# A change to a kernel

A Trainium2 kernel in Tile for eight cores. Each change is traced through the code before it is run; then its result is given, and at the end why.

## The inputs

From the reference program:

~~~python
D_MODEL = 1024
BATCH = 1
SEQ = 512
DEPTH = 1
D_RNN = D_MODEL // 2
N_RNN_BLOCKS = 8
RNN_BLOCK = D_RNN // N_RNN_BLOCKS
CONV_WIDTH = 4
CONV_LEFT = 2
LRU_C = 8.0
N_ATTN_HEADS = 8
HEAD_DIM = 64
D_ATTN = N_ATTN_HEADS * HEAD_DIM
DILATED_PATTERNS = ((128, 1), (512, 4), (2048, 16))
Q_BLOCK = 128
N_BUCKETS = 32
MAX_DISTANCE = 1024
D_MIX = D_RNN + D_ATTN
D_IN = 2 * D_RNN + 3 * D_ATTN
D_FF = 4 * D_MODEL
EPS = 1e-6
NEG_INF = -1e30
kernel_name = "hybrid_rglru_dilated_attn_block"
_drawn_inputs = setup_float32
def setup_float32(seed: int = 0) -> dict:
    key = jax.random.key(0)
    ks = jax.random.split(key, 24)
    f32 = jnp.float32
    def nrm(k, shape, s):
        return jax.random.normal(k, shape, f32) * s
    def gain(k, shape):
        return 1.0 + 0.02 * jax.random.normal(k, shape, f32)
    def lam(k):
        u = jax.random.uniform(k, (DEPTH, D_RNN), f32, minval=0.9, maxval=0.999)
        s = u ** (1.0 / LRU_C)
        return jnp.log(s) - jnp.log1p(-s)
    return {
        "x": jax.random.normal(ks[0], (BATCH, SEQ, D_MODEL), f32),
        "attn_norm_g": gain(ks[1], (DEPTH, D_MODEL)),
        "w_in": nrm(ks[2], (DEPTH, D_MODEL, D_IN), D_MODEL ** -0.5),
        "conv_w": nrm(ks[3], (DEPTH, CONV_WIDTH, D_RNN), CONV_WIDTH ** -0.5),
        "conv_b": nrm(ks[4], (DEPTH, D_RNN), 0.01),
        "lru_wa_fwd": nrm(ks[5], (DEPTH, N_RNN_BLOCKS, RNN_BLOCK, RNN_BLOCK), RNN_BLOCK ** -0.5),
        "lru_ba_fwd": nrm(ks[6], (DEPTH, D_RNN), 0.01),
        "lru_wx_fwd": nrm(ks[7], (DEPTH, N_RNN_BLOCKS, RNN_BLOCK, RNN_BLOCK), RNN_BLOCK ** -0.5),
        "lru_bx_fwd": nrm(ks[8], (DEPTH, D_RNN), 0.01),
        "lru_lam_fwd": lam(ks[9]),
        "lru_wa_bwd": nrm(ks[10], (DEPTH, N_RNN_BLOCKS, RNN_BLOCK, RNN_BLOCK), RNN_BLOCK ** -0.5),
        "lru_ba_bwd": nrm(ks[11], (DEPTH, D_RNN), 0.01),
        "lru_wx_bwd": nrm(ks[12], (DEPTH, N_RNN_BLOCKS, RNN_BLOCK, RNN_BLOCK), RNN_BLOCK ** -0.5),
        "lru_bx_bwd": nrm(ks[13], (DEPTH, D_RNN), 0.01),
        "lru_lam_bwd": lam(ks[14]),
        "rel_bias": nrm(ks[15], (N_BUCKETS, N_ATTN_HEADS), 0.5),
        "norm_rnn_g": gain(ks[16], (DEPTH, D_RNN)),
        "norm_attn_g": gain(ks[17], (DEPTH, D_ATTN)),
        "w_out": nrm(ks[18], (DEPTH, D_MIX, D_MODEL), D_MIX ** -0.5),
        "mlp_norm_g": gain(ks[19], (DEPTH, D_MODEL)),
        "w_up": nrm(ks[20], (DEPTH, D_MODEL, D_FF), D_MODEL ** -0.5),
        "w_down": nrm(ks[21], (DEPTH, D_FF, D_MODEL), D_FF ** -0.5),
        "final_norm_g": gain(ks[22], (D_MODEL,)),
    }
def setup_float32(seed=0):
    import zlib
    import numpy as np
    out = dict(_drawn_inputs(seed))
    spreads = {}
    factors = {'lru_ba_fwd': 41.056,
     'lru_bx_fwd': 31.713,
     'lru_ba_bwd': 41.651,
     'lru_bx_bwd': 30.773,
     'norm_rnn_g': 74.933,
     'norm_attn_g': 79.315,
     'mlp_norm_g': 14.172,
     'final_norm_g': 22.615}
    for name, (base, spread) in spreads.items():
        noise = np.random.default_rng([zlib.crc32(name.encode()), seed]).standard_normal(out[name].shape)
        drawn = base * np.exp(spread * noise) if base else spread * noise
        out[name] = __import__('jax').numpy.asarray(drawn.astype(out[name].dtype))
    for name, factor in factors.items():
        out[name] = (out[name] * factor).astype(out[name].dtype)
    return out
def setup_inputs():
    return {k: jnp.asarray(v).astype(jnp.bfloat16) for k, v in setup_float32(0).items()}
~~~

## The kernel

This version passes the check below.

~~~python
import math
from contextlib import ExitStack
import ml_dtypes
import numpy as np
from concourse import bass, mybir
from concourse.masks import make_identity
from concourse.libnrt import (
    CoreAddress,
    get_dma_mask_from_physical,
    logical_to_physical_core_id,
)
BF = mybir.dt.bfloat16
F32 = mybir.dt.float32
A = mybir.AluOpType
AF = mybir.ActivationFunctionType
GROUPS = [list(range(8))]
SEQ = 512
EPS = 1e-6
def input_shard_spec():
    eight = ("core_a", "core_b", "hbm")
    return {
        "conv_w": (None, None, eight),
        "conv_b": (None, eight),
        "lru_wa_fwd": (None, eight, None, None),
        "lru_wx_fwd": (None, eight, None, None),
        "lru_wa_bwd": (None, eight, None, None),
        "lru_wx_bwd": (None, eight, None, None),
        "lru_ba_fwd": (None, eight),
        "lru_bx_fwd": (None, eight),
        "lru_lam_fwd": (None, eight),
        "lru_ba_bwd": (None, eight),
        "lru_bx_bwd": (None, eight),
        "lru_lam_bwd": (None, eight),
        "rel_bias": (None, eight),
        "w_up": (None, None, "core_a"),
        "w_down": (None, None, "core_a"),
        "w_out": (None, None, "core_a"),
        "mlp_norm_g": (None, "core_a"),
        "final_norm_g": ("core_a",),
    }
def bucket_table():
    d = np.arange(1024, dtype=np.int64) - 511
    n = np.abs(d)
    nf = np.maximum(n, 1).astype(np.float32)
    large = 8 + (
        np.log(nf / np.float32(8)) / np.float32(math.log(1024 / 8)) * np.float32(8)
    ).astype(np.int32)
    large = np.minimum(large, 15)
    bucket = np.where(d > 0, 16, 0) + np.where(n < 8, n, large)
    table = np.zeros((35, 1024), np.float32)
    table[bucket, np.arange(1024)] = 1.0
    count = (
        (n <= 64).astype(np.int32)
        + ((n <= 256) & (d % 4 == 0)).astype(np.int32)
        + ((n <= 1024) & (d % 16 == 0)).astype(np.int32)
    )
    rest = np.where(count > 0, np.log(np.maximum(count, 1)), -1e30).astype(np.float32)
    for i in range(32, 35):
        table[i] = rest.astype(ml_dtypes.bfloat16).astype(np.float32)
        rest = np.where(count > 0, rest - table[i], 0.0).astype(np.float32)
    return (-table).astype(ml_dtypes.bfloat16)
def kernel(tc, ins, outs):
    nc = tc.nc
    E = mybir.EngineType
    with (
        tc.sbuf_pool(name="sb", bufs=1) as sb,
        tc.sbuf_pool(name="rot", bufs=2) as rot,
        tc.psum_pool(name="ps", bufs=1) as ps,
        tc.manual_schedule(engines={E.PE, E.Activation, E.DVE, E.SP}),
    ):
        body(tc, nc, ins, outs, sb, rot, ps)
def body(tc, nc, ins, outs, sb, rot, ps):
    out = outs[0]
    V, S, G, T = nc.vector, nc.scalar, nc.gpsimd, nc.tensor
    def bank(tag, shape, dtype=F32, bufs=1):
        return ps.tile(shape, dtype, tag=tag, name=tag, bufs=bufs)
    def bt(shape, dtype=F32):
        return bank("bt", shape, dtype, 2)
    def bg(shape, dtype=F32):
        return bank("bg", shape, dtype, 2)
    sync = mybir.DependencyInfo(mybir.DependencyClass.Sync, mybir.DependencyReason.DATA)
    def after(d, first):
        tc.add_manual_dep(d.ins, first.ins.name, sync, reason="order of the DMA queue")
    ident = sb.tile([128, 128], BF, name="ident")
    make_identity(nc, ident[:])
    x = sb.tile([128, 4, 1024], BF, name="x")
    xin = ins["x"][0].rearrange("(a p) d -> p a d", p=128)
    for e, a, n in ((nc.sync, 0, 1), (S, 1, 1), (S, 2, 2)):
        e.dma_start(out=x[:, a : a + n, :], in_=xin[:, a : a + n, :])
    pr = sb.tile([12, 128], BF, name="pr")
    prg = sb.tile([8, 128], BF, name="prg")
    S.dma_start(out=pr[1:5, 0:64], in_=ins["conv_w"][0])
    S.preload_act_table_set("natural_log_exp_and_others")
    relb = sb.tile([35, 1], BF, name="relb")
    V.memset(relb[32:35, :], 1.0)
    nc.sync.dma_start(out=relb[0:32, :], in_=ins["rel_bias"][:, :])
    table_d = nc.inline_tensor(bucket_table(), name="table_d")
    table = sb.tile([35, 1024], BF, name="table")
    nc.sync.dma_start(out=table[:], in_=table_d[:])
    nc.sync.dma_start(out=prg[:], in_=ins["attn_norm_g"][0].rearrange("(a b) -> a b", a=8))
    pid = nc.sync.partition_id()
    gpid = G.partition_id()
    win = sb.tile([128, 8, 5, 64], BF, name="win")
    w_in = ins["w_in"][0].rearrange("(k p) (b d) -> p b k d", p=128, b=5)
    for b in range(5):
        nc.sync.dma_start(out=win[:, :, b, :], in_=w_in[:, b, :, bass.ds(pid * 64, 64)])
    G.dma_start(out=pr[0:1, 0:64], in_=ins["conv_b"][:, :])
    for h, d in enumerate(("fwd", "bwd")):
        c = slice(64 * h, 64 * h + 64)
        G.dma_start(out=pr[5:6, c], in_=ins["lru_lam_" + d][:, :])
        G.dma_start(out=pr[6:7, c], in_=ins["lru_ba_" + d][:, :])
        G.dma_start(out=pr[7:8, c], in_=ins["lru_bx_" + d][:, :])
    G.dma_start(out=pr[8:12, :], in_=ins["mlp_norm_g"][0].rearrange("(a b) -> a b", a=4))
    gw = sb.tile([128, 2, 4], BF, name="gw")
    gwf = sb.tile([128, 2, 4], F32, name="gwf")
    for h, d in enumerate(("rnn", "attn")):
        G.dma_start(out=gw[:, h], in_=ins["norm_%s_g" % d][0].rearrange("(p q) -> p q", q=4))
    onesb = sb.tile([128, 128], BF, name="onesb")
    warm = sb.tile([128, 512], BF, name="warm")
    V.memset(warm[:], 0.0)
    V.memset(onesb[:], 1.0)
    wg = sb.tile([128, 2, 128], BF, name="wg")
    V.memset(wg[:], 0.0)
    eps = sb.tile([128, 1], F32, name="eps")
    V.memset(eps[:], EPS)
    lnhalf = sb.tile([128, 1], F32, name="lnhalf")
    V.memset(lnhalf[:], math.log(0.5))
    ones2 = sb.tile([128, 1], BF, name="ones2")
    V.memset(ones2[:], 1.0 / 512)
    diag = sb.tile([128, 5, 128], BF, name="diag")
    V.memset(diag[:], 0.0)
    xr = sb.tile([128, SEQ + 4], BF, name="xr")
    V.memset(xr[:, 0:2], 0.0)
    V.memset(xr[:, SEQ + 2 : SEQ + 4], 0.0)
    uup = sb.tile([128, 16, 128], BF, name="uup")
    fin = x[:].rearrange("p g (h d) -> p g h d", h=2)
    h2p = sb.tile([128, 4, 128], BF, name="h2p")
    s2p = sb.tile([128, 1], F32, name="s2p")
    tail = sb.tile([128, 8, 67], F32, name="tail")
    vv = sb.tile([128, 4, 128], BF, name="vv")
    V.memset(vv[:, :, 64:128], 1.0)
    vec = sb.tile([1, 1024], F32, name="vec")
    hank = sb.tile([128, 896], F32, name="hank")
    wo = sb.tile([128, 2, 4, 512], BF, name="wo")
    w_out = ins["w_out"][0].rearrange("(h p q) d -> h p q d", h=2, q=4)
    wup = sb.tile([128, 8, 2048], BF, name="wup")
    wdn = sb.tile([128, 32, 512], BF, name="wdn")
    xg = sb.tile([128, 512], BF, name="xg")
    def load_down(i):
        at = (pid // 4) * 2048 + 512 * i if i < 4 else (pid // 4) * -2048 + 512 * i
        return nc.sync.dma_start(
            out=wdn[:, 4 * i : 4 * i + 4],
            in_=ins["w_down"][0][bass.ds(at, 512), :].rearrange("(k p) f -> p k f", p=128),
        )
    def load_up(i):
        f, at = i % 4, (pid // 4) * 512 if i < 4 else (pid // 4) * -512 + 512
        return nc.sync.dma_start(
            out=wup[:, i // 4 * 4 : i // 4 * 4 + 4, 512 * f : 512 * f + 512],
            in_=ins["w_up"][0][bass.ds(at, 512), 512 * f : 512 * f + 512].rearrange(
                "(k p) f -> p k f", p=128
            ),
        )
    def heat(n, tag, cols=512):
        w = bank(tag, [128, 512], F32, 2 if tag in ("bt", "bg") else 1)
        for _ in range(n):
            T.matmul(w[:, 0:cols], warm[:, 0:128], warm[:, 0:cols], start=True, stop=True)
    def heat_on(tile):
        w = bank("b3", [128, 512])
        T.matmul(w[:, 0:128], tile[:, 0:128], tile[:, 0:128], start=True, stop=True)
    heat(5, "bg")
    xt = sb.tile([128, 8, SEQ], BF, name="xt", tag="xt")
    ss = sb.tile([128, 4], F32, name="ss")
    prs = bank("b4", [128, SEQ])
    junk = sb.tile([128, 1024], BF, name="junk", tag="junk")
    def turn(a):
        tp = bt([128, 8, 128], BF)
        for k in range(8):
            T.transpose(tp[:, k], x[:, a, 128 * k : 128 * k + 128], ident[:])
        t = slice(128 * a, 128 * a + 128)
        (S.copy if a % 2 else V.tensor_copy)(xt[:, :, t], tp[:])
    def square(a):
        if a < 2:
            V.tensor_tensor_reduce(
                junk[:], x[:, a], x[:, a], 1.0, 0.0, op0=A.mult, op1=A.add,
                accum_out=ss[:, a : a + 1],
            )
            return
        t = slice(128 * a, 128 * a + 128)
        g = bank("b%d" % a, [128, 128])
        for k in range(8):
            T.matmul(g[:], xt[:, k, t], xt[:, k, t], start=k == 0, stop=k == 7)
        V.tensor_tensor_reduce(
            junk[:, 0:128], g[:], ident[:], 1.0, 0.0, op0=A.mult, op1=A.add,
            accum_out=ss[:, a : a + 1],
        )
    def gain(e, b):
        e.tensor_tensor(
            win[:, :, b, :], win[:, :, b, :], gin[:].unsqueeze(2).to_broadcast([128, 8, 64]), op=A.mult
        )
    for h, d in enumerate(("fwd", "bwd")):
        s = slice(64 * h, 64 * h + 64)
        nc.sync.dma_start(out=wg[s, 0, s], in_=ins["lru_wa_" + d][0, 0])
        nc.sync.dma_start(out=wg[s, 1, s], in_=ins["lru_wx_" + d][0, 0])
    nc.sync.dma_start(out=wo[:, 0], in_=w_out[0])
    square(0)
    turn(0)
    turn(1)
    square(1)
    V.tensor_copy(pr[0:5, 64:128], pr[0:5, 0:64])
    rv = sb.tile([128, 4], F32, name="rv")
    rvh = sb.tile([128, 4], BF, name="rvh")
    rvl = sb.tile([128, 4], BF, name="rvl")
    dr = sb.tile([128, 2, 4, 128], BF, name="dr")
    def factor_in(a):
        S.activation(ss[:, a], ss[:, a], AF.Ln, bias=eps[:], scale=1.0 / 1024)
        S.activation(rvh[:, a], ss[:, a], AF.Exp, scale=-0.5)
        S.activation(rv[:, a], ss[:, a], AF.Exp, scale=-0.5)
    def low(a):
        V.tensor_tensor(rvl[:, a], rv[:, a], rvh[:, a], op=A.subtract)
    def spread(a, i):
        n = a.stop - a.start
        V.tensor_tensor(
            dr[:, i, a], ident[:].unsqueeze(1).to_broadcast([128, n, 128]),
            (rvh, rvl)[i][:, a].unsqueeze(2).to_broadcast([128, n, 128]), op=A.mult,
        )
    def tap(t):
        for e, h, u in ((0, slice(0, 64), t), (64, slice(64, 128), 4 - t)):
            w = pt[h, 1 + t : 2 + t]
            if t < 2:
                V.tensor_scalar(diag[h, u, :], ident[h, :], w, None, op0=A.mult)
            else:
                S.activation(diag[h, u, :], ident[h, :], AF.Copy, scale=w)
    factor_in(slice(0, 2))
    turn(2)
    turn(3)
    prt = bank("b1", [128, 8], BF)
    T.transpose(prt[:], prg[:], ident[0:8, 0:8])
    gin = sb.tile([128, 8], BF, name="gin")
    V.tensor_copy(gin[:], prt[:])
    gain(V, 0)
    gain(G, 1)
    pvs = []
    for i in range(2):
        pvs.append(bg([1, 512]))
        T.matmul(pvs[i][:], relb[:], table[:, 512 * i : 512 * i + 512], start=True, stop=True)
    for i in range(2):
        S.copy(vec[:, 512 * i : 512 * i + 512], pvs[i][:])
    spread(slice(0, 2), 0)
    low(slice(0, 2))
    square(2)
    spread(slice(0, 2), 1)
    square(3)
    factor_in(slice(2, 4))
    prt2 = bt([128, 12], BF)
    T.transpose(prt2[:], pr[:], ident[0:12, 0:12])
    pt = sb.tile([128, 12], F32, name="pt")
    V.tensor_copy(pt[:], prt2[:])
    sp = sb.tile([128, 6], F32, name="sp")
    sp4 = sb.tile([128, 2], F32, name="sp4")
    V.tensor_scalar(sp[:, 0:1], pt[:, 5:6], -1.0, None, op0=A.mult)
    V.tensor_tensor(sp[:, 1:2], sp[:, 0:1], pt[:, 5:6], op=A.min)
    S.activation(sp[:, 2:3], sp[:, 1:2], AF.Exp)
    S.activation(sp[:, 3:4], sp[:, 2:3], AF.Ln, bias=1.0)
    tap(2)
    tap(3)
    tap(0)
    spread(slice(2, 4), 0)
    low(slice(2, 4))
    spread(slice(2, 4), 1)
    tap(1)
    V.tensor_scalar(sp[:, 4:5], sp[:, 0:1], 0.0, 4.0, op0=A.max, op1=A.mult)
    V.scalar_tensor_tensor(sp4[:, 0:1], sp[:, 3:4], 4.0, sp[:, 4:5], op0=A.mult, op1=A.add)
    hb = sb.tile([128, 2], F32, name="hb")
    V.tensor_scalar(hb[:], pt[:, 6:8], 0.5, None, op0=A.mult)
    V.tensor_scalar(sp4[:, 1:2], sp4[:, 0:1], -1.0, None, op0=A.mult)
    pa = bank("b1", [128, SEQ])
    for k in range(8):
        T.matmul(
            pa[:], win[:, k, 0:2].rearrange("p a b -> p (a b)"), xt[:, k],
            start=k == 0, stop=k == 7,
        )
        if k == 5:
            for i in range(2):
                T.matmul(
                    prs[:], onesb[:], dr[:, i].rearrange("p a t -> p (a t)"), start=i == 0, stop=i == 1
                )
    R = sb.tile([128, SEQ], F32, name="R", tag="R")
    S.copy(R[:], prs[:])
    S.preload_act_table_set("gelu_apprx_tanh_and_others")
    vap = vec[:]
    nc.sync.dma_start(
        out=hank[:],
        in_=bass.AP(tensor=vap.tensor, offset=vap.offset, ap=[vap.ap[0], [1, 128], [1, 896]]),
    )
    nc.sync.dma_start(out=wo[:, 1], in_=w_out[1])
    for b in range(2, 5):
        gain(G, b)
    G.tensor_copy(gwf[:], gw[:])
    G.memset(tail[:], 0.0)
    G.tensor_copy(
        xg[:],
        x[:].rearrange("p a d -> p (a d)")[:, bass.ds((gpid % 4) * 1024 + (gpid // 4) * 512, 512)],
    )
    G.memset(tail[:], 0.0)
    def gain_out(h, q):
        return G.tensor_tensor(
            wo[:, h, q], wo[:, h, q], gwf[:, h, q : q + 1].to_broadcast([128, 512]), op=A.mult
        )
    for f in range(2):
        load_up(f)
    pb = bank("b2", [128, SEQ])
    pvv = bank("b3", [128, 4, 64])
    halves = (slice(0, 256), slice(256, 512))
    for t in (slice(0, 258), slice(258, 512)):
        o = slice(t.start + 2, t.stop + 2)
        V.tensor_tensor(xr[0:64, o], pa[0:64, t], R[0:64, t], op=A.mult)
        V.tensor_tensor(xr[64:128, o], pa[0:64, ::-1][:, t], R[0:64, ::-1][:, t], op=A.mult)
    gt = sb.tile([64, SEQ], BF, name="gt")
    V.tensor_tensor(gt[:], pa[64:128, :], R[64:128, :], op=A.mult)
    def qk(k):
        T.matmul(
            pb[:], win[:, k, 2:4].rearrange("p a b -> p (a b)"), xt[:, k], start=k == 0, stop=k == 7
        )
    for k in range(4):
        qk(k)
    pcs = [bt([128, 256]), bt([128, 256])]
    for i in range(2):
        for t in range(5):
            o = 256 * i + t
            T.matmul(pcs[i][:], diag[:, t], xr[:, o : o + 256], start=t == 0, stop=t == 4)
    xc = sb.tile([128, SEQ], BF, name="xc")
    S.activation(xc[:, halves[0]], pcs[0][:], AF.Identity, bias=pt[:, 0:1])
    gl = sb.tile([64, SEQ], BF, name="gl")
    S.activation(gl[:], gt[:], AF.Gelu_apprx_tanh)
    d = V.tensor_scalar(xc[:, halves[1]], pcs[1][:], pt[:, 0:1], None, op0=A.add)
    for f in range(2, 7):
        after(load_up(f), d)
    for q in range(4):
        V.tensor_scalar(wo[:, 0, q], wo[:, 0, q], gwf[:, 0, q : q + 1], None, op0=A.mult)
    pgr = bg([128, SEQ])
    pgi = bg([128, SEQ])
    thr = sb.tile([128, SEQ], F32, name="thr", tag="thr")
    thi = sb.tile([128, SEQ], F32, name="thi", tag="thi")
    for i, h in enumerate(halves):
        T.matmul(pgr[:, h], wg[:, 0], xc[:, h], start=True, stop=True)
        T.matmul(pgi[:, h], wg[:, 1], xc[:, h], start=True, stop=True)
        S.activation(thr[:, h], pgr[:, h], AF.Tanh, bias=hb[:, 0:1], scale=0.5)
        S.activation(thi[:, h], pgi[:, h], AF.Tanh, bias=hb[:, 1:2], scale=0.5)
        if i == 0:
            qk(4)
    for k in range(5, 8):
        qk(k)
    for a in range(4):
        for k in range(8):
            T.matmul(
                pvv[:, a], xt[:, k, 128 * a : 128 * a + 128], win[:, k, 4], start=k == 0, stop=k == 7
            )
    qt = sb.tile([64, SEQ], BF, name="qt")
    V.scalar_tensor_tensor(
        qt[:].rearrange("p (a t) -> p a t", a=4),
        pb[0:64].rearrange("p (a t) -> p a t", a=4)[:, :, ::-1],
        -0.125,
        R[0:64].rearrange("p (a t) -> p a t", a=4)[:, :, ::-1],
        op0=A.mult, op1=A.mult,
    )
    kt = sb.tile([64, SEQ], BF, name="kt")
    V.tensor_tensor(kt[:], pb[64:128, :], R[64:128, :], op=A.mult)
    V.tensor_tensor(vv[:, :, 0:64], pvv[:], rv[:].unsqueeze(2).to_broadcast([128, 4, 64]), op=A.mult)
    u = sb.tile([128, SEQ], F32, name="u")
    S.activation(u[:], thr[:], AF.Tanh, bias=sp4[:, 0:1], scale=sp4[:, 0:1])
    S.preload_act_table_set("natural_log_exp_and_others")
    gx = sb.tile([128, SEQ], BF, name="gx")
    G.tensor_tensor(thi[:], thi[:], xc[:], op=A.mult)
    last_gx = G.tensor_tensor(gx[:], thi[:], xc[:], op=A.add)
    aa = sb.tile([128, SEQ], F32, name="aa", tag="aa")
    S.activation(aa[:], thr[:], AF.Exp, bias=sp4[:, 1:2], scale=sp4[:, 1:2])
    a2 = sb.tile([128, SEQ], F32, name="a2")
    last_a2 = G.tensor_tensor(a2[:], aa[:], aa[:], op=A.mult)
    for q in range(4):
        after(gain_out(1, q), last_a2)
    ptt = sb.tile([128, 4, SEQ], BF, name="ptt", tag="ptt")
    yr = sb.tile([64, 2, 4, 128], BF, name="yr")
    ya = sb.tile([64, 2, 4, 128], BF, name="ya")
    sc, lgs, nms, p_s, tps = {}, {}, {}, {}, {}
    def score(a, tag):
        sc[a] = bank(tag, [128, SEQ], F32, 2 if tag == "bg" else 1)
        T.matmul(sc[a][:], qt[:, 128 * a : 128 * a + 128], kt[:], start=True, stop=True)
    def bias(a):
        lgs[a] = rot.tile([128, SEQ], F32, name="lg", bufs=4)
        nms[a] = rot.tile([128, 1], F32, name="nm", bufs=4)
        o = 384 - 128 * a
        V.tensor_tensor_reduce(
            lgs[a][:], sc[a][:], hank[:, o : o + SEQ], 1.0, 3e38, op0=A.add, op1=A.min,
            accum_out=nms[a][:],
        )
    def expo(a):
        p_s[a] = rot.tile([128, SEQ], BF, name="p", bufs=4)
        S.activation(p_s[a][:], lgs[a][:], AF.Exp, bias=nms[a][:], scale=-1.0)
    def turn_p(a):
        tps[a] = bt([128, 4, 128], BF)
        for k in range(4):
            T.transpose(tps[a][:, k], p_s[a][:, 128 * k : 128 * k + 128], ident[:])
    def keep_p(a, e=V.tensor_copy):
        e(ptt[:, :, 128 * a : 128 * a + 128], tps[a][:, :, ::-1])
    py = {0: bank("b4", [128, 2, 128])}
    rc = sb.tile([64, 4, 128], F32, name="rc")
    def invert(a):
        i, g = a.start // 2, slice(a.start % 2, a.start % 2 + a.stop - a.start)
        S.activation(rc[:, a], py[i][64:128, g], AF.Ln)
        S.activation(rc[:, a], rc[:, a], AF.Exp, scale=-1.0)
    def weigh(a):
        i, g = a.start // 2, slice(a.start % 2, a.start % 2 + a.stop - a.start)
        return V.tensor_tensor(ya[:, 0, a], py[i][0:64, g], rc[:, a], op=A.mult)
    def pv(a, i):
        for k in range(4):
            T.matmul(
                py[i][:, a % 2], vv[:, k], ptt[:, k, 128 * a : 128 * a + 128],
                start=k == 0, stop=k == 3,
            )
    score(0, "b1")
    score(1, "b2")
    bias(0)
    expo(0)
    score(2, "bg")
    bias(1)
    expo(1)
    heat(1, "b3")
    bias(2)
    expo(2)
    score(3, "b1")
    heat_on(lgs[1])
    V.scalar_tensor_tensor(a2[:], a2[:], 1.0, u[:], op0=A.add, op1=A.mult)
    S.activation(a2[:], a2[:], AF.Ln)
    cf = sb.tile([128, SEQ], BF, name="cf")
    S.activation(cf[:], a2[:], AF.Exp, bias=lnhalf[:], scale=0.5)
    bias(3)
    expo(3)
    turn_p(0)
    heat(1, "b3")
    turn_p(1)
    heat(3, "b3")
    keep_p(0)
    turn_p(2)
    keep_p(1)
    pv(0, 0)
    pv(1, 0)
    bb = sb.tile([128, SEQ], F32, name="bb", tag="bb")
    V.tensor_tensor(bb[:], cf[:], gx[:], op=A.mult)
    hh = sb.tile([128, SEQ], BF, name="hh")
    keep_p(2, S.copy)
    heat(1, "b3")
    turn_p(3)
    V.tensor_tensor_scan(hh[:], aa[:], bb[:], 0.0, op0=A.mult, op1=A.add)
    py[1] = bank("b2", [128, 2, 128])
    pv(2, 1)
    heat(1, "b3")
    keep_p(3, S.copy)
    pv(3, 1)
    hs = sb.tile([64, SEQ], BF, name="hs")
    V.tensor_tensor(hs[:], hh[0:64, :], hh[64:128, ::-1], op=A.add)
    V.tensor_tensor(
        yr[:, 0].rearrange("p g t -> p (g t)"), hs[:], gl[:], op=A.mult
    )
    V.tensor_copy(yr[:, 1], yr[:, 0])
    invert(slice(0, 2))
    invert(slice(2, 4))
    weigh(slice(0, 2))
    S.copy(ya[:, 1, 0:2], ya[:, 0, 0:2])
    last_y = weigh(slice(2, 4))
    V.tensor_copy(ya[:, 1, 2:4], ya[:, 0, 2:4])
    yg = sb.tile([128, 2, 4, 128], BF, name="yg")
    stack = ExitStack()
    cc = stack.enter_context(
        tc.collective(
            replica_groups=GROUPS, shared_outs=[yg[:, 0], yg[:, 1], h2p[:], s2p[:], uup[:], fin, tail[:]], sems=10
        )
    )
    sems = cc.sems
    incs = []
    for h, y in enumerate((yr, ya)):
        incs.append(
            cc.remote_dma_broadcast_einops(
                yg[:, h], y[:].rearrange("p j g t -> p (j g) t"), remote_sem=sems[6 * h],
                rearrange="R (p q) S f -> S (R p) q f", sizes=dict(q=4),
            )
        )
    for h in range(2):
        cc.wait_inc(sems[6 * h], incs[h], acquire=[yg[:, h]])
    after(load_up(7), last_y)
    gb = sb.tile([128, 512], BF, name="gb")
    d = nc.sync.dma_start(
        out=gb[:],
        in_=ins["final_norm_g"][:].rearrange("(a b) -> a b", a=1).to_broadcast([128, 512]),
    )
    after(d, last_y)
    for i in range(2):
        after(load_down(i), last_y)
    heat(5, "bg")
    ysq = sb.tile([128, 2, 4, 128], BF, name="ysq", tag="thi")
    rm = sb.tile([128, 2], F32, name="rm")
    def square_y(h):
        V.tensor_tensor(ysq[:, h, 0:2], yg[:, h, 0:2], yg[:, h, 0:2], op=A.mult)
        S.activation(ysq[:, h, 2:4], yg[:, h, 2:4], AF.Square)
    def mix(z, h, c, qs=range(4)):
        for q in qs:
            T.matmul(z[:], yg[:, h, q], wo[:, h, q, c], start=q == 0, stop=q == 3)
    def factor(h):
        pm = bank("bg", [128, 1], F32, 2)
        for q in range(4):
            T.matmul(pm[:], ysq[:, h, q], ones2[:], start=q == 0, stop=q == 3)
        S.activation(rm[:, h : h + 1], pm[:], AF.Ln, bias=eps[:])
        S.activation(rm[:, h : h + 1], rm[:, h : h + 1], AF.Exp, scale=-0.5)
    zt = sb.tile([128, 512], F32, name="zt", tag="R")
    x2b = sb.tile([128, 512], BF, name="x2b")
    h2 = sb.tile([128, 4, 128], BF, name="h2")
    quarters = (slice(0, 256), slice(256, 512))
    zr = bank("b1", [128, 512])
    za = [bank("b2", [128, 256]), bank("b3", [128, 256])]
    square_y(0)
    mix(zr, 0, slice(0, 512), range(2))
    factor(0)
    mix(zr, 0, slice(0, 512), range(2, 4))
    square_y(1)
    V.scalar_tensor_tensor(zt[:], zr[:], rm[:, 0:1], xg[:], op0=A.mult, op1=A.add)
    factor(1)
    mix(za[0], 1, quarters[0])
    mix(za[1], 1, quarters[1])
    for q, c in enumerate(quarters):
        V.scalar_tensor_tensor(x2b[:, c], za[q][:], rm[:, 1:2], zt[:, c], op0=A.mult, op1=A.add)
    for q in range(2):
        th = bt([128, 2, 128], BF)
        for k in range(2):
            c = 256 * q + 128 * k
            T.transpose(th[:, k], x2b[:, c : c + 128], ident[:])
        for k in range(2):
            i = 2 * q + k
            g = pt[:, 8 + i : 9 + i]
            if q:
                last_h = V.tensor_scalar(h2[:, i], th[:, k], g, None, op0=A.mult)
            else:
                S.activation(h2[:, i], th[:, k], AF.Copy, scale=g)
    def route(arm, rank):
        node = arm.logical - arm.logical % 8 + rank
        phys = logical_to_physical_core_id(node, arm.node_id_4)
        core = CoreAddress.from_physical(phys)
        return dict(
            pid=core.pnc,
            routing_id=core.rid,
            dma_engine_mask=get_dma_mask_from_physical(arm.pa.phys, phys),
        )
    def engines(arm, src, dst):
        a, b = (
            logical_to_physical_core_id(arm.logical - arm.logical % 8 + r, arm.node_id_4)
            for r in (src, dst)
        )
        return bin(get_dma_mask_from_physical(a, b)).count("1")
    def swap(dst, src, sem):
        for arm in tc.SwitchCoreId([mybir.EngineType.Pool], n=128):
            cc.remote_dma(
                dst, src, remote_sem=sem, local_sem=sems[9], **route(arm, arm.logical % 8 ^ 4)
            )
    def arrive(*what):
        for arm in tc.SwitchCoreId([mybir.EngineType.Pool], n=128):
            me = arm.logical % 8
            for dst, sem in what:
                cc.wait_inc(sem, engines(arm, me ^ 4, me), acquire=[dst])
    swap(h2p[:], h2[:], sems[7])
    for i in range(2, 5):
        after(load_down(i), last_h)
    arrive((h2p[:], sems[7]))
    uu = sb.tile([128, 16, 128], BF, name="uu")
    pu = [bg([128, 4, 128]), bg([128, 4, 128]), bank("b4", [128, 4, 128]), bank("b1", [128, 4, 128])]
    acts = []
    def up(f, ks):
        for j in range(4):
            c = 128 * (4 * f + j)
            for k in ks:
                T.matmul(
                    pu[f][:, j], wup[:, k, c : c + 128], (h2 if k < 4 else h2p)[:, k % 4],
                    start=k == 0 and j == 0, stop=k == 7 and j == 3,
                )
    def act(f):
        rl = rot.tile([128, 4, 128], BF, name="rl")
        S.activation(rl[:], pu[f][:], AF.Relu)
        q = slice(4 * f, 4 * f + 4)
        acts.append(V.tensor_tensor(uu[:, q], rl[:], rl[:], op=A.mult))
        swap(uup[:, q], uu[:, q], sems[1 + f])
    for ks in ((0, 1), (2, 3)):
        for f in range(4):
            up(f, ks)
    x2 = sb.tile([128, 512], F32, name="x2", tag="aa")
    sq = sb.tile([128, 512], BF, name="sq")
    s2 = sb.tile([128, 1], F32, name="s2")
    s2t = sb.tile([128, 2], F32, name="s2t")
    r3 = sb.tile([128, 1], F32, name="r3")
    for q, c in enumerate(quarters):
        V.scalar_tensor_tensor(x2[:, c], za[q][:], rm[:, 1:2], zt[:, c], op0=A.mult, op1=A.add)
    S.activation(sq[:], x2[:], AF.Square, accum_out=s2[:])
    swap(s2p[:], s2[:], sems[8])
    for f in range(4):
        up(f, range(4, 8))
        act(f)
    for f in range(3):
        after(load_down(5 + f), acts[f])
    arrive((s2p[:], sems[8]))
    for f in range(4):
        arrive((uup[:, 4 * f : 4 * f + 4], sems[1 + f]))
    x3 = sb.tile([128, 512], F32, name="x3", tag="bb")
    sq3 = sb.tile([128, 192], BF, name="sq3")
    chunks = (slice(0, 192), slice(192, 384), slice(384, 512))
    pd = [
        bank(t, [128, c.stop - c.start], F32, 1 + (t == "bt"))
        for t, c in zip(("b2", "b3", "bt"), chunks)
    ]
    res = sb.tile([128, 4, 2, 512], BF, name="res", tag="xt")
    tc_ = tail[:, 0, 0:64].bitcast(BF)
    def down(q, us, k0, ks):
        c = chunks[q]
        for k in ks:
            T.matmul(
                pd[q][:], us[:, k], wdn[:, k0 + k, c], start=k0 + k == 0, stop=k0 + k == 31
            )
    def join(q):
        c = chunks[q]
        V.scalar_tensor_tensor(x3[:, c], pd[q][:], r3[:], x2[:, c], op0=A.mult, op1=A.add)
        S.activation(
            sq3[:, 0 : c.stop - c.start], x3[:, c], AF.Square, accum_out=tail[:, 0, 64 + q : 65 + q]
        )
        (V if q else G).tensor_tensor(
            tc_ if q == 2 else fin[:, 0, 0, c], x3[:, c], gb[:, c], op=A.mult
        )
        for arm in tc.SwitchCoreId([mybir.EngineType.Pool], n=128):
            me = arm.logical % 8
            if me:
                src, dst = (
                    (tail[:, 0], tail[:, me])
                    if q == 2
                    else (fin[:, 0, 0, c], fin[:, me % 4, me // 4, c])
                )
                cc.remote_dma(
                    dst, src, remote_sem=sems[5], local_sem=sems[9], **route(arm, 0)
                )
    for q in range(3):
        down(q, uu, 0, range(16))
    V.tensor_tensor(s2t[:, 0:1], s2[:], s2p[:], op=A.add)
    V.tensor_scalar(s2t[:, 1:2], s2t[:, 0:1], 1.0 / 1024, EPS, op0=A.mult, op1=A.add)
    V.reciprocal(r3[:], s2t[:, 1:2])
    for q in range(3):
        down(q, uup, 16, range(12))
    for q in range(3):
        down(q, uup, 16, range(12, 16))
        join(q)
    for arm in tc.SwitchCoreId([mybir.EngineType.Pool], n=128):
        me = arm.logical % 8
        sent = 6 * engines(arm, me, me ^ 4) + (3 * engines(arm, me, 0) if me else 0)
        cc.wait_inc(
            sems[9], sent, acquire_for_writing=[h2[:], s2[:], uu[:], fin, tail[:]], block_collective=True
        )
        if me == 0:
            cc.wait_entry_barrier(synchronizes=[fin, tail[:]])
            cc.wait_inc(
                sems[5], 3 * sum(engines(arm, r, 0) for r in range(1, 8)),
                acquire=[fin, tail[:]],
            )
    stack.close()
    r4 = sb.tile([128, 4], F32, name="r4")
    V.tensor_reduce(
        r4[:], tail[:, :, 64:67].rearrange("p (h g) q -> p g h q", h=2),
        axis=mybir.AxisListType.XY, op=A.add,
    )
    S.activation(r4[:], r4[:], AF.Ln, bias=eps[:], scale=1.0 / 1024)
    S.activation(r4[:], r4[:], AF.Exp, scale=-0.5)
    ends = tail[:, :, 0:64].bitcast(BF).rearrange("p (h g) d -> p g h d", h=2)
    out_g = out[0].rearrange("(g p) d -> p g d", p=128)
    for g in range(4):
        r = r4[:, g : g + 1]
        V.tensor_scalar(res[:, g, :, 0:384], fin[:, g, :, 0:384], r, None, op0=A.mult)
        S.activation(res[:, g, :, 384:512], ends[:, g], AF.Copy, scale=r)
        nc.sync.dma_start(out=out_g[:, g], in_=res[:, g].rearrange("p h d -> p (h d)"))
~~~

## The check

Each version is built for the chip and then run in the instruction-level simulator with its race detector on. The run must end, and the outputs must be finite and agree with the reference within bounds. A version can fail by a data race, a semaphore race, a deadlock, NaN or inf, wrong values, a read of memory that it has not written, or a refusal by the build. The simulator fills memory that was never written with NaN and refuses most reads of bytes that still belong to an earlier tile. Tile gives a tile its slot at its first write; tiles of one tag take their slots in the order in which the code first writes them, while other ready work may be reordered; a deadlock over slots is found when the kernel is built.

## Change 1, to the kernel above

~~~diff
--- before.py
+++ after.py
@@ -123,8 +123,6 @@
     V.memset(wg[:], 0.0)
     eps = sb.tile([128, 1], F32, name="eps")
     V.memset(eps[:], EPS)
-    lnhalf = sb.tile([128, 1], F32, name="lnhalf")
-    V.memset(lnhalf[:], math.log(0.5))
     ones2 = sb.tile([128, 1], BF, name="ones2")
     V.memset(ones2[:], 1.0 / 512)
     diag = sb.tile([128, 5, 128], BF, name="diag")
@@ -152,11 +150,12 @@
             out=wdn[:, 4 * i : 4 * i + 4],
             in_=ins["w_down"][0][bass.ds(at, 512), :].rearrange("(k p) f -> p k f", p=128),
         )
-    def load_up(i):
+    def load_up(i, ks=(0, 4)):
         f, at = i % 4, (pid // 4) * 512 if i < 4 else (pid // 4) * -512 + 512
+        a, b = ks
         return nc.sync.dma_start(
-            out=wup[:, i // 4 * 4 : i // 4 * 4 + 4, 512 * f : 512 * f + 512],
-            in_=ins["w_up"][0][bass.ds(at, 512), 512 * f : 512 * f + 512].rearrange(
+            out=wup[:, i // 4 * 4 + a : i // 4 * 4 + b, 512 * f : 512 * f + 512],
+            in_=ins["w_up"][0][bass.ds(at + 128 * a, 128 * (b - a)), 512 * f : 512 * f + 512].rearrange(
                 "(k p) f -> p k f", p=128
             ),
         )
@@ -256,7 +255,7 @@
     pt = sb.tile([128, 12], F32, name="pt")
     V.tensor_copy(pt[:], prt2[:])
     sp = sb.tile([128, 6], F32, name="sp")
-    sp4 = sb.tile([128, 2], F32, name="sp4")
+    sp4 = sb.tile([128, 3], F32, name="sp4")
     V.tensor_scalar(sp[:, 0:1], pt[:, 5:6], -1.0, None, op0=A.mult)
     V.tensor_tensor(sp[:, 1:2], sp[:, 0:1], pt[:, 5:6], op=A.min)
     S.activation(sp[:, 2:3], sp[:, 1:2], AF.Exp)
@@ -273,6 +272,7 @@
     hb = sb.tile([128, 2], F32, name="hb")
     V.tensor_scalar(hb[:], pt[:, 6:8], 0.5, None, op0=A.mult)
     V.tensor_scalar(sp4[:, 1:2], sp4[:, 0:1], -1.0, None, op0=A.mult)
+    V.tensor_scalar(sp4[:, 2:3], sp4[:, 0:1], 0.5, None, op0=A.mult)
     pa = bank("b1", [128, SEQ])
     for k in range(8):
         T.matmul(
@@ -286,7 +286,7 @@
                 )
     R = sb.tile([128, SEQ], F32, name="R", tag="R")
     S.copy(R[:], prs[:])
-    S.preload_act_table_set("gelu_apprx_tanh_and_others")
+    S.preload_act_table_set("exp_and_others")
     vap = vec[:]
     nc.sync.dma_start(
         out=hank[:],
@@ -308,6 +308,8 @@
         )
     for f in range(2):
         load_up(f)
+    for q in range(3):
+        gain_out(0, q)
     pb = bank("b2", [128, SEQ])
     pvv = bank("b3", [128, 4, 64])
     halves = (slice(0, 256), slice(256, 512))
@@ -331,12 +333,18 @@
     xc = sb.tile([128, SEQ], BF, name="xc")
     S.activation(xc[:, halves[0]], pcs[0][:], AF.Identity, bias=pt[:, 0:1])
     gl = sb.tile([64, SEQ], BF, name="gl")
-    S.activation(gl[:], gt[:], AF.Gelu_apprx_tanh)
+    gp = sb.tile([64, SEQ], F32, name="gp")
+    S.activation(gp[:], gt[:], AF.Square, scale=math.sqrt(0.044715))
     d = V.tensor_scalar(xc[:, halves[1]], pcs[1][:], pt[:, 0:1], None, op0=A.add)
-    for f in range(2, 7):
+    for f in range(2, 6):
         after(load_up(f), d)
-    for q in range(4):
-        V.tensor_scalar(wo[:, 0, q], wo[:, 0, q], gwf[:, 0, q : q + 1], None, op0=A.mult)
+    after(load_up(6, (0, 2)), d)
+    def fold(h, q):
+        V.tensor_scalar(wo[:, h, q], wo[:, h, q], gwf[:, h, q : q + 1], None, op0=A.mult)
+    fold(0, 3)
+    V.scalar_tensor_tensor(gp[:], gp[:], 1.0, gt[:], op0=A.add, op1=A.mult)
+    for q in range(2):
+        fold(1, q)
     pgr = bg([128, SEQ])
     pgi = bg([128, SEQ])
     thr = sb.tile([128, SEQ], F32, name="thr", tag="thr")
@@ -367,17 +375,22 @@
     V.tensor_tensor(kt[:], pb[64:128, :], R[64:128, :], op=A.mult)
     V.tensor_tensor(vv[:, :, 0:64], pvv[:], rv[:].unsqueeze(2).to_broadcast([128, 4, 64]), op=A.mult)
     u = sb.tile([128, SEQ], F32, name="u")
-    S.activation(u[:], thr[:], AF.Tanh, bias=sp4[:, 0:1], scale=sp4[:, 0:1])
-    S.preload_act_table_set("natural_log_exp_and_others")
-    gx = sb.tile([128, SEQ], BF, name="gx")
-    G.tensor_tensor(thi[:], thi[:], xc[:], op=A.mult)
-    last_gx = G.tensor_tensor(gx[:], thi[:], xc[:], op=A.add)
+    S.activation(u[:], thr[:], AF.Tanh, bias=sp4[:, 2:3], scale=sp4[:, 2:3])
     aa = sb.tile([128, SEQ], F32, name="aa", tag="aa")
     S.activation(aa[:], thr[:], AF.Exp, bias=sp4[:, 1:2], scale=sp4[:, 1:2])
     a2 = sb.tile([128, SEQ], F32, name="a2")
-    last_a2 = G.tensor_tensor(a2[:], aa[:], aa[:], op=A.mult)
-    for q in range(4):
-        after(gain_out(1, q), last_a2)
+    S.activation(a2[:], aa[:], AF.Square, bias=1.0)
+    S.activation(gp[:], gp[:], AF.Tanh, scale=math.sqrt(2.0 / math.pi))
+    gx = sb.tile([128, SEQ], BF, name="gx")
+    G.tensor_tensor(thi[:], thi[:], xc[:], op=A.mult)
+    G.tensor_tensor(gx[:], thi[:], xc[:], op=A.add)
+    G.tensor_tensor(a2[:], a2[:], u[:], op=A.mult)
+    cf = sb.tile([128, SEQ], BF, name="cf")
+    G.tensor_scalar(cf[:], a2[:], 1.0 / 16, 0.5, op0=A.mult, op1=A.pow)
+    G.tensor_tensor(gp[:], gp[:], gt[:], op=A.mult)
+    last_gl = G.tensor_tensor(gl[:], gp[:], gt[:], op=A.add)
+    for q in range(2, 4):
+        after(gain_out(1, q), last_gl)
     ptt = sb.tile([128, 4, SEQ], BF, name="ptt", tag="ptt")
     yr = sb.tile([64, 2, 4, 128], BF, name="yr")
     ya = sb.tile([64, 2, 4, 128], BF, name="ya")
@@ -404,13 +417,10 @@
         e(ptt[:, :, 128 * a : 128 * a + 128], tps[a][:, :, ::-1])
     py = {0: bank("b4", [128, 2, 128])}
     rc = sb.tile([64, 4, 128], F32, name="rc")
-    def invert(a):
-        i, g = a.start // 2, slice(a.start % 2, a.start % 2 + a.stop - a.start)
-        S.activation(rc[:, a], py[i][64:128, g], AF.Ln)
-        S.activation(rc[:, a], rc[:, a], AF.Exp, scale=-1.0)
     def weigh(a):
         i, g = a.start // 2, slice(a.start % 2, a.start % 2 + a.stop - a.start)
-        return V.tensor_tensor(ya[:, 0, a], py[i][0:64, g], rc[:, a], op=A.mult)
+        S.copy(rc[:, a], py[i][64:128, g])
+        return V.tensor_tensor(ya[:, 0, a], py[i][0:64, g], rc[:, a], op=A.divide)
     def pv(a, i):
         for k in range(4):
             T.matmul(
@@ -428,44 +438,39 @@
     bias(2)
     expo(2)
     score(3, "b1")
-    heat_on(lgs[1])
-    V.scalar_tensor_tensor(a2[:], a2[:], 1.0, u[:], op0=A.add, op1=A.mult)
-    S.activation(a2[:], a2[:], AF.Ln)
-    cf = sb.tile([128, SEQ], BF, name="cf")
-    S.activation(cf[:], a2[:], AF.Exp, bias=lnhalf[:], scale=0.5)
+    turn_p(0)
+    keep_p(0, S.copy)
+    heat(1, "b3")
+    turn_p(1)
     bias(3)
     expo(3)
-    turn_p(0)
-    heat(1, "b3")
-    turn_p(1)
-    heat(3, "b3")
-    keep_p(0)
-    turn_p(2)
-    keep_p(1)
-    pv(0, 0)
-    pv(1, 0)
+    heat(2, "b3")
     bb = sb.tile([128, SEQ], F32, name="bb", tag="bb")
     V.tensor_tensor(bb[:], cf[:], gx[:], op=A.mult)
+    pv(0, 0)
+    turn_p(2)
+    keep_p(1, S.copy)
     hh = sb.tile([128, SEQ], BF, name="hh")
-    keep_p(2, S.copy)
+    V.tensor_tensor_scan(hh[:], aa[:], bb[:], 0.0, op0=A.mult, op1=A.add)
     heat(1, "b3")
     turn_p(3)
-    V.tensor_tensor_scan(hh[:], aa[:], bb[:], 0.0, op0=A.mult, op1=A.add)
+    pv(1, 0)
+    keep_p(2, S.copy)
     py[1] = bank("b2", [128, 2, 128])
     pv(2, 1)
     heat(1, "b3")
     keep_p(3, S.copy)
     pv(3, 1)
+    weigh(slice(0, 2))
     hs = sb.tile([64, SEQ], BF, name="hs")
     V.tensor_tensor(hs[:], hh[0:64, :], hh[64:128, ::-1], op=A.add)
-    V.tensor_tensor(
+    S.copy(ya[:, 1, 0:2], ya[:, 0, 0:2])
+    S.preload_act_table_set("natural_log_exp_and_others")
+    last_r = V.tensor_tensor(
         yr[:, 0].rearrange("p g t -> p (g t)"), hs[:], gl[:], op=A.mult
     )
-    V.tensor_copy(yr[:, 1], yr[:, 0])
-    invert(slice(0, 2))
-    invert(slice(2, 4))
-    weigh(slice(0, 2))
-    S.copy(ya[:, 1, 0:2], ya[:, 0, 0:2])
+    after(load_up(6, (2, 4)), last_r)
+    G.tensor_copy(yr[:, 1], yr[:, 0])
     last_y = weigh(slice(2, 4))
     V.tensor_copy(ya[:, 1, 2:4], ya[:, 0, 2:4])
     yg = sb.tile([128, 2, 4, 128], BF, name="yg")
@@ -487,14 +492,7 @@
     for h in range(2):
         cc.wait_inc(sems[6 * h], incs[h], acquire=[yg[:, h]])
     after(load_up(7), last_y)
-    gb = sb.tile([128, 512], BF, name="gb")
-    d = nc.sync.dma_start(
-        out=gb[:],
-        in_=ins["final_norm_g"][:].rearrange("(a b) -> a b", a=1).to_broadcast([128, 512]),
-    )
-    after(d, last_y)
-    for i in range(2):
-        after(load_down(i), last_y)
+    after(load_down(0), last_y)
     heat(5, "bg")
     ysq = sb.tile([128, 2, 4, 128], BF, name="ysq", tag="thi")
     rm = sb.tile([128, 2], F32, name="rm")
@@ -520,25 +518,24 @@
     mix(zr, 0, slice(0, 512), range(2))
     factor(0)
     mix(zr, 0, slice(0, 512), range(2, 4))
+    V.scalar_tensor_tensor(zt[:], zr[:], rm[:, 0:1], xg[:], op0=A.mult, op1=A.add)
     square_y(1)
-    V.scalar_tensor_tensor(zt[:], zr[:], rm[:, 0:1], xg[:], op0=A.mult, op1=A.add)
     factor(1)
     mix(za[0], 1, quarters[0])
     mix(za[1], 1, quarters[1])
-    for q, c in enumerate(quarters):
-        V.scalar_tensor_tensor(x2b[:, c], za[q][:], rm[:, 1:2], zt[:, c], op0=A.mult, op1=A.add)
-    for q in range(2):
-        th = bt([128, 2, 128], BF)
-        for k in range(2):
-            c = 256 * q + 128 * k
-            T.transpose(th[:, k], x2b[:, c : c + 128], ident[:])
-        for k in range(2):
-            i = 2 * q + k
-            g = pt[:, 8 + i : 9 + i]
-            if q:
-                last_h = V.tensor_scalar(h2[:, i], th[:, k], g, None, op0=A.mult)
-            else:
-                S.activation(h2[:, i], th[:, k], AF.Copy, scale=g)
+    def join_y(dst, c):
+        a = za[c.start // 256][:, c.start % 256 : c.start % 256 + c.stop - c.start]
+        V.scalar_tensor_tensor(dst[:, c], a, rm[:, 1:2], zt[:, c], op0=A.mult, op1=A.add)
+    for k in range(4):
+        c = slice(128 * k, 128 * k + 128)
+        join_y(x2b, c)
+        th = bt([128, 128], BF)
+        T.transpose(th[:], x2b[:, c], ident[:])
+        g = pt[:, 8 + k : 9 + k]
+        if k < 2:
+            S.activation(h2[:, k], th[:], AF.Copy, scale=g)
+        else:
+            last_h = V.tensor_scalar(h2[:, k], th[:], g, None, op0=A.mult)
     def route(arm, rank):
         node = arm.logical - arm.logical % 8 + rank
         phys = logical_to_physical_core_id(node, arm.node_id_4)
@@ -565,16 +562,22 @@
             for dst, sem in what:
                 cc.wait_inc(sem, engines(arm, me ^ 4, me), acquire=[dst])
     swap(h2p[:], h2[:], sems[7])
-    for i in range(2, 5):
+    for i in range(1, 5):
         after(load_down(i), last_h)
+    gb = sb.tile([128, 512], BF, name="gb")
+    d = nc.sync.dma_start(
+        out=gb[:],
+        in_=ins["final_norm_g"][:].rearrange("(a b) -> a b", a=1).to_broadcast([128, 512]),
+    )
+    after(d, last_h)
     arrive((h2p[:], sems[7]))
     uu = sb.tile([128, 16, 128], BF, name="uu")
     pu = [bg([128, 4, 128]), bg([128, 4, 128]), bank("b4", [128, 4, 128]), bank("b1", [128, 4, 128])]
     acts = []
     def up(f, ks):
-        for j in range(4):
-            c = 128 * (4 * f + j)
-            for k in ks:
+        for k in ks:
+            for j in range(4):
+                c = 128 * (4 * f + j)
                 T.matmul(
                     pu[f][:, j], wup[:, k, c : c + 128], (h2 if k < 4 else h2p)[:, k % 4],
                     start=k == 0 and j == 0, stop=k == 7 and j == 3,
@@ -593,15 +596,15 @@
     s2 = sb.tile([128, 1], F32, name="s2")
     s2t = sb.tile([128, 2], F32, name="s2t")
     r3 = sb.tile([128, 1], F32, name="r3")
-    for q, c in enumerate(quarters):
-        V.scalar_tensor_tensor(x2[:, c], za[q][:], rm[:, 1:2], zt[:, c], op0=A.mult, op1=A.add)
+    for c in quarters:
+        join_y(x2, c)
     S.activation(sq[:], x2[:], AF.Square, accum_out=s2[:])
     swap(s2p[:], s2[:], sems[8])
     for f in range(4):
         up(f, range(4, 8))
         act(f)
-    for f in range(3):
-        after(load_down(5 + f), acts[f])
+    for i, f in enumerate((0, 1, 3)):
+        after(load_down(5 + i), acts[f])
     arrive((s2p[:], sems[8]))
     for f in range(4):
         arrive((uup[:, 4 * f : 4 * f + 4], sems[1 + f]))
@@ -624,7 +627,7 @@
         c = chunks[q]
         V.scalar_tensor_tensor(x3[:, c], pd[q][:], r3[:], x2[:, c], op0=A.mult, op1=A.add)
         S.activation(
-            sq3[:, 0 : c.stop - c.start], x3[:, c], AF.Square, accum_out=tail[:, 0, 64 + q : 65 + q]
+            sq3[:, 0 : c.stop - c.start], x3[:, c], AF.Square, scale=1.0 / 32, accum_out=tail[:, 0, 64 + q : 65 + q]
         )
         (V if q else G).tensor_tensor(
             tc_ if q == 2 else fin[:, 0, 0, c], x3[:, c], gb[:, c], op=A.mult
@@ -668,12 +671,16 @@
         r4[:], tail[:, :, 64:67].rearrange("p (h g) q -> p g h q", h=2),
         axis=mybir.AxisListType.XY, op=A.add,
     )
-    S.activation(r4[:], r4[:], AF.Ln, bias=eps[:], scale=1.0 / 1024)
+    S.activation(r4[:], r4[:], AF.Ln, bias=eps[:])
     S.activation(r4[:], r4[:], AF.Exp, scale=-0.5)
     ends = tail[:, :, 0:64].bitcast(BF).rearrange("p (h g) d -> p g h d", h=2)
     out_g = out[0].rearrange("(g p) d -> p g d", p=128)
-    for g in range(4):
+    halves_of = [(0, slice(0, 1)), (0, slice(1, 2))] + [(g, slice(0, 2)) for g in range(1, 4)]
+    for g, h in halves_of:
         r = r4[:, g : g + 1]
-        V.tensor_scalar(res[:, g, :, 0:384], fin[:, g, :, 0:384], r, None, op0=A.mult)
-        S.activation(res[:, g, :, 384:512], ends[:, g], AF.Copy, scale=r)
-        nc.sync.dma_start(out=out_g[:, g], in_=res[:, g].rearrange("p h d -> p (h d)"))
+        V.tensor_scalar(res[:, g, h, 0:384], fin[:, g, h, 0:384], r, None, op0=A.mult)
+        S.activation(res[:, g, h, 384:512], ends[:, g, h], AF.Copy, scale=r)
+        nc.sync.dma_start(
+            out=out_g[:, g, 512 * h.start : 512 * h.stop],
+            in_=res[:, g, h].rearrange("p h d -> p (h d)"),
+        )
~~~

### Trace

1. The hunks, in order.
 - `lnhalf` is dropped.
 - `load_up` takes a `ks` range.
 - `sp4` grows to three columns, and column 2 is filled.
 - The table preload becomes `exp_and_others`.
 - `gain_out(0, q)` for q 0..2 goes to GpSimd.
 - Gelu becomes Square, a Vector step, Tanh and two GpSimd steps over the new `gp` [64,512] F32. `load_up(6)` is split. `fold` is added.
 - `u`, `a2`, `cf` are rebuilt, and `gx` moves.
 - `invert` becomes a copy plus divide.
 - The attention order over tags `bt`, `b2`, `b3`, `b4` changes.
 - The natural-log preload moves later. `yr[:, 1]` is copied on GpSimd.
 - `gb` and the `load_down` calls move.
 - `zt` comes before `square_y(1)`, and `h2` is made in four pieces through `join_y`.
 - `up` swaps its loops.
 - The 1/1024 moves from `r4` into the Square.
 - The first output row is split in two.

2. Names. Is `lnhalf` still read? Its only reader was the old `cf` activation, which is removed. `invert`, `last_gx` and `last_a2` have no reader left either. `heat_on` stays defined and unused. `cf` is created once, before `bb`. All closed.

3. `load_up(6, (0, 2))`: f=2, out `wup[:, 4:6, 1024:1536]`, rows at..at+255. `load_up(6, (2, 4))`: out `wup[:, 6:8, ...]`, rows at+256..at+511. The default (0, 4) gives the old ranges. `up(2, ...)` reads k=6,7 after both are traced, so every byte has a writer.

4. Could the second half hang the SP queue? It waits on `last_r`, a Vector multiply that needs `hs` and `gl`. Those come from Vector, PE, ScalarE, GpSimd and earlier loads, and no load behind it in the queue feeds them. No cycle.

5. Gains: is each `wo[:, h, q]` scaled once? (0,0..2) on GpSimd, (0,3) by `fold`, (1,0) and (1,1) by `fold`, (1,2) and (1,3) on GpSimd after `last_gl`. That is eight of eight. `fold(1, q)` makes Vector wait for the `wo[:, 1]` DMA, which is on SP before the loads held by `d`, and `d` precedes `fold` on Vector. Closed.

6. The recurrence arithmetic. With L = sp4·(1+thr), `aa` = exp(-L). The new `u` uses column 2 = sp4/2 as bias and scale, so u = tanh(L/2) = (1-a)/(1+a). `S.activation(a2[:], aa[:], AF.Square, bias=1.0)` gives (1+a)², and the product is 1-a². Then `1.0 / 16` and `pow` 0.5 give 0.25·sqrt(1-a²). The old value was 0.5·sqrt((1+a²)·tanh L) = 0.5·sqrt(1-a²). So `cf` is halved, and the linear scan halves `hh`.

7. Is that half restored? `gp` = 0.044715·x², then (gp+1)·x, then tanh with sqrt(2/pi), then gp·gt + gt = x(1+tanh) = 2·gelu(x). The old `gl` was gelu(x). The factors cancel in `hs * gl`. The values agree apart from rounding.

8. Can `pow` meet a negative base? thr is at least -1, so the affine of `u` is at least 0, and the tanh and the square are non-negative. At the edge, 0 to the 0.5 is 0. No NaN follows. The Trainium skill does not say whether GpSimd takes `pow` in a two-op scalar instruction. Both operands of these GpSimd steps are in SBUF, so the PSUM ban is not touched. The op remains the least supported point.

9. Waits among `gp`, ScalarE, Vector and GpSimd. ScalarE squares `gt` (a Vector result); Vector reads `gp` after that; ScalarE's Tanh comes much later, followed by the GpSimd multiply. Each is a RAW or WAR pair on a tile, so Tile adds the semaphores. ScalarE waits on nothing that follows its own Tanh. Closed.

10. Tables. Between the preloads ScalarE runs Identity, Square, Tanh, Exp and Copy. The Trainium skill's ScalarE page lists tanh beside exp in `exp_and_others` and says that the compiler back end loads a table before any activation that needs one. The last Ln before it, for `sp`, precedes the preload; the next Ln, in `factor(0)`, follows the natural-log preload.

11. Slots of `bt` (two). PE order: `turn_p(0)`, `turn_p(1)`, `pv(0,0)`, `turn_p(2)`, `turn_p(3)`, `pv(1,0)`, `pv(2,1)`, `pv(3,1)`. ScalarE order: `expo(2)`, `keep_p(0)`, `expo(3)`, `keep_p(1)`, `keep_p(2)`, `keep_p(3)`. `turn_p(2)` needs `keep_p(0)`, which needs only `turn_p(0)`. `turn_p(3)` needs `keep_p(1)` and `expo(3)`; `expo(3)` needs `bias(3)`, which needs `score(3)`, issued before `turn_p(0)`. `bb` stalls Vector on GpSimd, and the last `keep_p` calls are on ScalarE. No cycle.

12. Banks. `py[0]` is on b4, and pv(0) ends its group before pv(1) starts, so that start costs nothing. `py[1]` takes b2 after `bias(1)`. In `weigh`, ScalarE reads partitions 64..127 into `rc`, and Vector's divide waits on `rc`, with one PSUM and one SBUF input. Legal, and ordered. The sums come from the ones in `vv` and are positive.

13. `hs` reads quadrants 0 and 2 of one tile; Tile guards that pair. The next Vector step reads `hs` and `gl` from partition 0. Closed. `G.tensor_copy(yr[:, 1], yr[:, 0])` is traced ahead of the broadcast that reads `yr`, so that DMA waits for it.

14. The `h2` loop. k=0: za[0] columns 0:128; k=1: 128:256; k=3: za[1] 128:256. The third `th` waits for ScalarE's read of the first; Vector joins, then waits on one transpose, each already issued in PE order. `x2` through `join_y` uses columns 0:256 of each bank, as before. `zt` needs `factor(0)`, which needs only `ysq` half 0. Fine.

15. `up` with k outer. Does the single start survive? k=0, j=0 starts and clears the bank's bits. j=1..3 at k=0 find clear bits and overwrite, as the Trainium skill's PSUM page states. k=1 then adds. The other pass, (2,3), and 4..7 carry no start. The stop is on k=7, j=3, the last instruction. Sums are right.

16. `load_down`: 0, then 1..4, then 5,6,7 after acts 0, 1, 3; all eight written. `gb` is written after `last_h` and read in `join`. (x/32)² = x²/1024 in all three partial sums, so dropping the scale in `r4` matches. Output: g=0 gives columns 0:512 and 512:1024, g=1..3 full rows. Covered once.

17. Forecast. No fault was found. The riskiest new access is the `gp`/`cf` chain on GpSimd, closed by its traced tile dependencies and the factor 0.25·2 of steps 6 and 7; the residue is whether `pow` is accepted there. A pass is expected.

Verdict before the run: it passes the check (chance of passing: 85 in 100).

### Result

The version was refused by the build.

~~~text
AssertionError: tensor_scalar on nc.gpsimd: op0=mult and op1=pow must each be one of bypass, add, subtract, mult, max, min, is_equal, is_gt, is_ge, is_le, is_lt, the Pool engine's TENSOR_SCALAR op set (neuron-cc: NCC_IXCG966 "Instruction engine check failed (Pool)"; a bit-vector op pair is a Vector-engine-only form there, NCC_IBIR766). not_equal and the bit-vector ops run on nc.vector.tensor_scalar; divide, pow, mod and abs_max on neither engine's tensor_scalar
~~~

## Trying a fix

The message refuses a `tensor_scalar` on `nc.gpsimd` with `op0=mult` and `op1=pow`. The only such call is the change's `G.tensor_scalar(cf[:], a2[:], 1.0 / 16, 0.5, op0=A.mult, op1=A.pow)`, the point that steps 8 and 17 left open. The Pool list holds no `pow`, and the last sentence bars it on Vector's `tensor_scalar` too, so swapping engines cures nothing. No other `tensor_scalar` uses `pow` or `divide`; the `divide` in `weigh` is a `tensor_tensor`, which the message does not name. The repair must supply 0.25·sqrt(a2), because step 7's doubled `gl` relies on it. ScalarE gives it as exp(0.5·ln(a2/16)). Placed after `expo(2)`, with the natural-log preload moved up before it, this still needs one table switch, since only Exp and copies lie between there and the next Ln.

~~~diff
--- before.py
+++ after.py
@@ -387,5 +387,4 @@
     G.tensor_tensor(a2[:], a2[:], u[:], op=A.mult)
     cf = sb.tile([128, SEQ], BF, name="cf")
-    G.tensor_scalar(cf[:], a2[:], 1.0 / 16, 0.5, op0=A.mult, op1=A.pow)
     G.tensor_tensor(gp[:], gp[:], gt[:], op=A.mult)
     last_gl = G.tensor_tensor(gl[:], gp[:], gt[:], op=A.add)
@@ -439,4 +438,7 @@
     expo(2)
     score(3, "b1")
+    S.preload_act_table_set("natural_log_exp_and_others")
+    S.activation(a2[:], a2[:], AF.Ln, scale=1.0 / 16)
+    S.activation(cf[:], a2[:], AF.Exp, scale=0.5)
     turn_p(0)
     keep_p(0, S.copy)
@@ -466,5 +468,4 @@
     V.tensor_tensor(hs[:], hh[0:64, :], hh[64:128, ::-1], op=A.add)
     S.copy(ya[:, 1, 0:2], ya[:, 0, 0:2])
-    S.preload_act_table_set("natural_log_exp_and_others")
     last_r = V.tensor_tensor(
         yr[:, 0].rearrange("p g t -> p (g t)"), hs[:], gl[:], op=A.mult
~~~

No `pow` remains. ScalarE's Ln waits for GpSimd's product in `a2`, whose inputs `u` and `a2` ScalarE wrote earlier, so no cycle arises, and `bb` still follows `cf`. A zero in `a2` would give minus infinity; the base kernel had the same edge. Only scale immediates are added, and no tile. The main risk is a fault that the early refusal hid, above all `divide` in `weigh`'s `tensor_tensor`. Chance of passing: 72 in 100.

The patched version stopped with an error in the simulator.

~~~text
concourse.bass_interp.WorkerFailure: Worker process crashed during simulation: 1 (exit code 1), 2 (exit code 1), 3 (exit code 1), 4 (exit code 1), 5 (exit code 1), 6 (exit code 1), 7 (exit code 1), 8 (exit code 1)
Worker 1 raised NotImplementedError: DVE TensorTensor wait:S[Activation_88]>=38 out=[dt.bfloat16@ya_441_set:[[1024, 64], [1, 256]]] in=[dt.float32@b4_442_set:[[256, 64], [1, 256]], dt.float32@rc_443_set:[[512, 64], [1, 256]]] op=AluOpType.divide  update:S[DVE_88]++1 layer=timed_kernel: divide has no VectorE implementation on trn2 (neuron-cc rejects it); use GpSimd
(The other workers' errors are in this exception's `raised`, and on stderr.)
~~~

### A second try, on top of the first

The first fault is gone: the version builds, and a second fault that the refusal hid now stops the simulator. All eight workers crash; the printed error is Worker 1's. It names a DVE TensorTensor with output `ya`, inputs `b4` and `rc`, and `op=AluOpType.divide`, which has no VectorE implementation on trn2. `py[0]` is the tile on `b4`, so this is `weigh(slice(0, 2))`; `weigh(slice(2, 4))` runs the same line on `b2`. The change brought it in by replacing `invert`. The message points to GpSimd, but the numerator and the sums lie in PSUM, which GpSimd cannot access. The repair must supply 1/sum in `rc` and a product. `V.reciprocal` already serves `r3`; reading the sums in place of `S.copy`, it keeps the change's removal of the Ln and Exp pair. No other printed line uses `divide`.

~~~diff
--- before.py
+++ after.py
@@ -419,6 +419,6 @@
     def weigh(a):
         i, g = a.start // 2, slice(a.start % 2, a.start % 2 + a.stop - a.start)
-        S.copy(rc[:, a], py[i][64:128, g])
-        return V.tensor_tensor(ya[:, 0, a], py[i][0:64, g], rc[:, a], op=A.divide)
+        V.reciprocal(rc[:, a], py[i][64:128, g])
+        return V.tensor_tensor(ya[:, 0, a], py[i][0:64, g], rc[:, a], op=A.mult)
     def pv(a, i):
         for k in range(4):
~~~

Both calls of `weigh` now use a reciprocal and a multiply, which Vector has. The multiply keeps one PSUM input, and `rc` gives it a tracked dependency. Each row's largest weight is exp of about 0, so the sum is positive and no infinity arises. Vector waits for the same `pv` groups as before, so no new cycle appears. What remains is a later fault in the part not yet simulated, such as a race around the collective or the moved loads. Chance of passing: 80 in 100.

The patched version passed the check.

The pass confirms that both refused ops are gone and that the values hold within the bounds; the patched version was not run on a chip. It cures both faults. It gives up part of the change: ScalarE takes the root by Ln and Exp again, and Vector inverts the sums. The first try's "only Exp and copies lie between there and the next Ln" is false: `square_y(0)` runs `AF.Square` there too.

## Why change 1 failed

Two rules decide the case, and both come from the messages: an ALU op must be in the op set of its engine for that instruction. GpSimd's `tensor_scalar` lacks `pow`, and on trn2 VectorE has no `divide` for a TensorTensor. The build enforced the first, which kept the second hidden until the simulator ran. Before the change, `cf` and `invert` each used ScalarE's Ln and Exp, and `weigh` only multiplied, so neither op was asked for.

On a chip. The build refuses this version, so no program exists and nothing reaches a chip.

The trace in hindsight. Step 8 reached the right line and called the op the least supported point, but tested only operand memory and the sign of the base. Step 17 repeated the open question, yet said that no fault was found and forecast a pass.

Step 12 is false where it calls the new `weigh` "Legal": it counted the PSUM and SBUF inputs and never tested `op=A.divide`. The simulator refused that op once the first fault was gone.

The printed code gave a warning for both, though not the rule: in the kernel before the change no line on any engine uses `pow` or `divide`, its GpSimd compute lines use `mult`, `add`, a copy or a memset, its roots are taken by `Ln` and `Exp`, and `V.reciprocal` serves `r3`.

The factor arithmetic of steps 6 and 7 holds: the patched version keeps the halved `cf` and the doubled `gl`, and its outputs agree with the reference.

To carry over. When a change brings an ALU op new to the kernel, such as `pow` in a GpSimd `tensor_scalar` or `divide` in a Vector `tensor_tensor`, check that op against that engine's and that instruction's op set, not only its operands' memory and values. An op that no line of the kernel uses is an open risk to weigh in the forecast, and a refusal of one such op does not clear the others.
